# A change to a kernel

A Trainium2 kernel in raw Bass. Each change is traced through the code before it is run; then its result is given, and at the end why.

## The inputs

From the reference program:

~~~python
D_MODEL = 1024
BATCH = 1
SEQ = 256
DEPTH = 2
CTX_LEN = 256
GRID_W = 64
N_BRANCH = 4
BRANCH_W = D_MODEL // N_BRANCH
HEAD_DIM = 64
GDN_HEADS = BRANCH_W // HEAD_DIM
GDN_CHUNK = 64
CONV_K = 5
RET_HEADS = BRANCH_W // HEAD_DIM
RET_CHUNK = 128
GQA_HEADS = BRANCH_W // HEAD_DIM
GQA_KV_HEADS = 2
Q_BLOCK = 128
FNET_GROUPS = 4
FNET_GROUP_DIM = BRANCH_W // FNET_GROUPS
ROPE_THETA = 10000.0
ROPE_FREQS = HEAD_DIM // 4
D_FF = 2816
N_EXPERTS = 8
TOP_K = 2
N_DENSE = (DEPTH + 1) // 2
N_MOE = DEPTH // 2
EPS = 1e-6
A_QKV = 3 * BRANCH_W
A_Z = BRANCH_W
A_AB = 4 * GDN_HEADS
B_W = 4 * BRANCH_W
C_Q = GQA_HEADS * HEAD_DIM
C_KV = 2 * GQA_KV_HEADS * HEAD_DIM
D_W = FNET_GROUPS * FNET_GROUP_DIM
OFF_B = A_QKV + A_Z + A_AB
OFF_C = OFF_B + B_W
OFF_D = OFF_C + C_Q + C_KV
P_IN = OFF_D + D_W
kernel_name = "hybrid_dit_prefix_block"
_drawn_inputs = setup_inputs
def setup_inputs(seed: int = 0) -> dict:
    key = jax.random.key(seed)
    ks = jax.random.split(key, 28)
    f32 = jnp.float32
    D = D_MODEL
    def nrm(k, shape, scale):
        return jax.random.normal(k, shape, f32) * scale
    dt = jnp.exp(jax.random.uniform(ks[10], (DEPTH, 2, GDN_HEADS), f32, math.log(1e-3), math.log(1e-1)))
    ret_base = np.log(-np.log1p(-(2.0 ** (-5.0 - np.arange(RET_HEADS)))))
    return {
        "x": nrm(ks[0], (BATCH, SEQ, D), 1.0),
        "c": nrm(ks[1], (BATCH, D), 1.0),
        "ctx": nrm(ks[2], (BATCH, CTX_LEN, D), 1.0),
        "c_ctx": nrm(ks[3], (D,), 1.0),
        "ada_w": nrm(ks[4], (DEPTH, D, 6 * D), 0.5 * D ** -0.5),
        "ada_b": nrm(ks[5], (DEPTH, 6 * D), 0.02),
        "norm_g": 1.0 + nrm(ks[6], (DEPTH, 4, D), 0.05),
        "w_in": nrm(ks[7], (DEPTH, D, P_IN), D ** -0.5),
        "conv_w": nrm(ks[8], (DEPTH, CONV_K, A_QKV), CONV_K ** -0.5),
        "gdn_a_log": jnp.log(jax.random.uniform(ks[9], (DEPTH, 2, GDN_HEADS), f32, 1.0, 16.0)),
        "gdn_dt_bias": dt + jnp.log(-jnp.expm1(-dt)),
        "gdn_norm_g": 1.0 + nrm(ks[11], (DEPTH, HEAD_DIM), 0.05),
        "ret_log_decay_raw": jnp.asarray(ret_base, dtype=f32) + nrm(ks[12], (DEPTH, 2, RET_HEADS), 0.1),
        "ret_norm_g": 1.0 + nrm(ks[13], (DEPTH, BRANCH_W), 0.05),
        "qk_norm_g": 1.0 + nrm(ks[14], (DEPTH, 2, HEAD_DIM), 0.05),
        "w_branch": nrm(ks[15], (DEPTH, N_BRANCH, BRANCH_W, D), BRANCH_W ** -0.5),
        "w_gate": nrm(ks[16], (DEPTH, N_BRANCH, D, D), D ** -0.5),
        "b_gate": nrm(ks[17], (DEPTH, N_BRANCH, D), 0.02),
        "w_out": nrm(ks[18], (DEPTH, D, D), D ** -0.5),
        "ffn_w1": nrm(ks[19], (N_DENSE, D, D_FF), D ** -0.5),
        "ffn_w3": nrm(ks[20], (N_DENSE, D, D_FF), D ** -0.5),
        "ffn_w2": nrm(ks[21], (N_DENSE, D_FF, D), D_FF ** -0.5),
        "moe_router": nrm(ks[22], (N_MOE, D, N_EXPERTS), D ** -0.5),
        "moe_w1": nrm(ks[23], (N_MOE, N_EXPERTS, D, D_FF), D ** -0.5),
        "moe_w3": nrm(ks[24], (N_MOE, N_EXPERTS, D, D_FF), D ** -0.5),
        "moe_w2": nrm(ks[25], (N_MOE, N_EXPERTS, D_FF, D), D_FF ** -0.5),
    }
def setup_inputs(seed=0):
    import zlib
    import numpy as np
    out = dict(_drawn_inputs(seed))
    spreads = {}
    factors = {'gdn_norm_g': 2.739, 'ret_norm_g': 3.147, 'qk_norm_g': 6.115, 'b_gate': 5.327}
    for name, (base, spread) in spreads.items():
        noise = np.random.default_rng([zlib.crc32(name.encode()), seed]).standard_normal(out[name].shape)
        drawn = base * np.exp(spread * noise) if base else spread * noise
        out[name] = __import__('jax').numpy.asarray(drawn.astype(out[name].dtype))
    for name, factor in factors.items():
        out[name] = (out[name] * factor).astype(out[name].dtype)
    return out
~~~

## The kernel

This version passes the check below. Parts that the changes do not touch are left out, as marked.

~~~python
from collections import namedtuple
from contextlib import ExitStack
import concourse.bass as bass
from concourse import mybir
F32 = mybir.dt.float32
F32R = mybir.dt.float32r
F16 = mybir.dt.float16
I32 = mybir.dt.int32
ACT = mybir.ActivationFunctionType
ALU = mybir.AluOpType
AX = mybir.AxisListType.X
P = 128
D = 1024
KD = D // P
SEQ = 256
TOK = 2 * SEQ
NT = TOK // P
DEPTH = 2
BW = 256
HD = 64
NH = BW // HD
OFF_Z, OFF_AB, OFF_RET, OFF_GQA, OFF_F = 768, 1024, 1040, 2064, 2576
D_FF = 2816
NF = D_FF // P
NE = 8
EPS = 1e-6
CW = 256
MW = 32
# ... lines 29 to 35 left out
CH = 64
HALO = 2
TAPS = 5
C_ID, C_ONE, C_U, C_BU, C_BL, C_BO, C_ROPE, C_FD, C_FT = 0, 128, 256, 384, 512, 640, 768, 896, 1152
# ... lines 40 to 52 left out
A_YT = A_FT + 2 * TOK
A_TR = A_YT + 4 * 2 * TOK
A_END = A_TR + 7168
A_GS = KD * TOK
A_WB = A_GS + 6 * D
# ... lines 58 to 69 stand in the diff
    "gq_sq": 1, "gq_rs": 1, "gq_n": 1, "gq_tp": 4, "gq_T": 4, "gq_s": 16, "gq_max": 16, "gq_e": 16, "gq_pt": 16, "gq_ptc": 16, "gq_o": 16, "gq_on": 16, "gq_yt": 2, "gq_y": 2,
    "rt_oc": 1, "rt_n": 1, "rt_tp": 4, "rt_T": 4, "rt_w": 1, "rt_wm": 8, "rt_wok": 4, "rt_s": 8, "rt_p": 8, "rt_o": 8, "rt_var": 1, "rt_rs": 1, "rt_on": 1, "rt_silu": 1, "rt_yt": 2, "rt_y": 2,
    "cT_mm": 8, "cT_ok": 8, "l2_sq": 1, "l2_rs": 1, "l2_ok": 1, "qk_mm": 4, "qk_ok": 4, "gl_mm": 1, "gl_ok": 1, "gl_e": 1,
    "gd_ng": 2, "gd_D": 4, "gd_E": 4, "gd_Eb": 4, "gd_Em": 1, "gd_kk": 2, "gd_M": 4, "gd_Xp": 2, "gd_Xv": 2, "gd_xt": 4, "gd_XT": 4,
    "gd_A": 4, "gd_R": 1, "gd_q": 2, "gd_k": 1, "qt_mm": 4, "qt_ok": 4,
    "lv_mm1": 20, "lv_T1": 20, "lv_mm2": 20, "lv_X": 20, "u_mm": 4, "u_ok": 4, "w_mm": 2, "w_ok": 2,
    "st_w": 14, "st_v": 14, "st_s": 14, "st_S": 14, "st_o": 16, "st_oc": 8, "st_oa": 8,
# ... lines 77 to 85 stand in the diff
        self.semaphore, self.base, self.raised = semaphore, base, 0
    def __call__(self, n):
# ... lines 88 to 93 left out
def build_program(nc, d, out):
    with ExitStack() as ctx:
# ... lines 96 to 99 left out
        bank = [ctx.enter_context(nc.psum_tensor(f"bank{i}", [P, 512], F32)) for i in range(8)]
# ... lines 101 to 103 left out
        uT = sb("uT", [P, KD, TOK])
        ring = sb("ring", [P, RING, KD * CW])
        arena = sb("arena", [P, A_END])
        colB = sb("colB", [P, 62])
        shift = sb("shift", [P, DEPTH, 2, KD, 2])
        scl = sb("scl", [P, DEPTH, 2, KD, 2])
        gpost = sb("gpost", [P, DEPTH, 2, KD, 2])
        stat = sb("stat", [P, 2, 4 * NT])
        bc = sb("bc", [P, 256 + HD + 2 * HD + 8 + 8 + 8])
# ... lines 113 to 116 left out
        S = sb("S", [P, 2, 2, P])
# ... lines 118 to 120 left out
        rt8 = misc[:, 0:KD * NE].rearrange("p (k e) -> p k e", k=KD)
        iota, pick = misc[:, KD * NE:KD * NE + P], misc[:, KD * NE + P:]
        ident = consts[:, C_ID:C_ID + P]
        ones = consts[:, C_ONE:C_ONE + P]
# ... lines 125 to 130 left out
        def area(at, *shape):
            n = 1
            for x in shape:
                n *= x
            v = arena[:, at:at + n]
            names = "abcd"[:len(shape)]
            if len(shape) == 1:
                return v
            return v.rearrange(f"p ({' '.join(names)}) -> p {' '.join(names)}",
                               **{names[i]: shape[i] for i in range(1, len(shape))})
# ... lines 141 to 154 left out
        GB = area(A_YT, 2, D)
        macc = area(A_YT + 2048, 2, D)
# ... lines 157 to 159 left out
        qtil = area(A_TR + 4096, 2, NT, BW)
        kdec = [area(at, NT, BW) for at in (A_CO + 2048, A_TR + 6144)]
# ... lines 162 to 167 stand in the diff
                    for q in range(2)]
        GB_END = A_YT + 2 * D
        dsp = parts("dsp", arena_at + 4 * GB_END, 3 * D, 3, D)
        x_hi = [nc.alloc_sbuf_tensor_at(f"x_hi{q}", [P, n, TOK], F32R, offset=arena_at + 4 * at)
                for q, (n, at) in enumerate(((6, A_HI), (2, GB_END + 6 * D)))]
        x_lo = nc.alloc_sbuf_tensor_at("x_lo", [P, KD, TOK], F32R, offset=u_at)
        hsp = parts("hsp", arena_at + 4 * A_HI, 3 * TOK, 3, TOK)
# ... lines 175 to 182 left out
        def x_high(k):
            return x_hi[k // 6][:, k % 6, :]
# ... lines 185 to 199 left out
        hid = area(0, NF, TOK)
# ... lines 201 to 215 left out
        misc_in, col_in, c_silu, prm_in = sem("misc_in"), sem("col_in"), sem("c_silu"), [sem("prm0"), sem("prm1")]
# ... lines 217 to 219 left out
        slot_free = sem("slot_free")
# ... lines 221 to 224 left out
            def link(ins):
                n[0] += 1
                ins.then_inc(s, 1)
                eng.wait_ge(s, n[0])
# ... lines 229 to 239 left out
        for l in range(DEPTH):
# ... lines 241 to 255 left out
            if l == 0:
                FFN0 = len(slots)
# ... lines 258 to 293 left out
        class Weights:
            def __init__(self, pe):
                self.pe, self.n = pe, 0
            def take(self):
# ... lines 298 to 303 stand in the diff
            def restore(l):
                sp.wait_ge(*sig[l].m_st(MW))
# ... lines 306 to 310 left out
            for n, (src, shape) in enumerate(slots):
# ... lines 312 to 315 left out
                if n >= RING:
                    sp.wait_ge(slot_free, n - RING + 1)
# ... lines 318 to 320 left out
                if n == WIN_SLOT[1][0] + RING - 1:
                    sp.wait_ge(*sig[0].po_h2(NT))
                    sp.dma_start(h_keep, h[:, 2:4, :]).then_inc(kept, 16)
                if n == 1:
                    sp.dma_start(ident, d["consts"][:, C_ID:C_ID + P]).then_inc(ident_in, 16)
                    sp.dma_start(misc[:, :], d["misc"]).then_inc(misc_in, 16)
                if n == FIRST - 1:
                    sp.dma_start(colB[:, :], d["cols"][0]).then_inc(prm_in[0], 16)
                    sp.dma_start(bc[:, :], d["params"][0].partition_broadcast(P)).then_inc(prm_in[0], 16)
                    sp.dma_start(consts[:, C_ONE:], d["consts"][:, C_ONE:]).then_inc(consts_in, 16)
                    sp.dma_start(halfc[:, :], d["halfc"]).then_inc(consts_in, 16)
            for j in range(LOADS):
                n = MOE0 + j
                sp.wait_ge(slot_free, n - RING + 1)
# ... lines 335 to 337 left out
            for t in range(2):
                sp.wait_ge(*sig[1].po_h2(t + 1))
# ... lines 340 to 342 left out
        def _(pe):
            W = Weights(pe)
            def transpose(dst, src):
                return pe.transpose(dst, src, ident)
            def prenorm_T(g_xs, g_tp, g_ok, tiles):
                pe.wait_ge(*g_xs(len(tiles)))
                for k in range(KD):
                    if k >= 4:
                        pe.wait_ge(*g_ok[k % 2](k // 2 - 1))
# ... lines 352 to 362 stand in the diff
                        at = PER * e
                        for c in range(NF // 2):
# ... lines 365 to 380 left out
                            pe.sem_inc(slot_free, 2)
# ... lines 382 to 506 left out
            for l in range(DEPTH):
# ... lines 508 to 886 left out
                for q in range(MW):
                    g, half = q // 2, q % 2
                    br, b = (3, 2, 1, 0)[g // 4], 4 * (g % 2)
                    pe.wait_ge(*g_wlo(q + 1))
                    if g >= 2 and half == 0:
                        pe.wait_ge(*s.mg_add(2 * g - 2))
# ... lines 893 to 899 left out
                    if half:
                        if g % 4 == 0:
                            pe.wait_ge(branch_in[br], 16 * (l + 1))
                        for m in range(2):
                            c = 2 * (g % 4) + m
                            for k in range(2):
                                mm = pe.matmul(bank[b + 2 + m][:, lo:TOK], wbr[:, (3 - br) % 2, k, P * c:P * (c + 1)],
# ... lines 907 to 936 stand in the diff
                            for m in range(2):
                                n = CW * (k % 4) + P * m
                                for i, (w, x) in enumerate(((0, x_high(k)), (0, x_lo[:, k, :]), (1, x_high(k)))):
                                    mm = pe.matmul(bank[4 * (c % 2) + 2 * j + m][:, :], dsp[w][:, q % 3, n:n + P], x,
                                                   start=(k == 0 and i == 0), stop=(k == KD - 1 and i == 2))
                        mm.then_inc(g_used.up, 1)
                    pe.wait_ge(*s.f_hid(NF))
# ... lines 944 to 950 stand in the diff
                                    mm = pe.matmul(bank[2 * t + hf][:, :], hsp[x][:, f % 3, P * t:P * (t + 1)],
                                                   dsp[w][:, q % 3, 512 * hf:512 * (hf + 1)],
                                                   start=(f == 0 and x == w == 0), stop=(f == NF - 1 and x == 1))
                        mm.then_inc(g_used.up, 1)
                    W.n += 3 * NF // 2
                    pe.wait_ge(*g_used(MW + 3 * NF))
# ... lines 957 to 967 stand in the diff
                    pe.matmul(bank[1][:, 0:NE], tri, msk[:, 0, :], start=True, stop=True)
                    for m, (a, b) in enumerate(((ones, tri), (ones, ones))):
                        c = slice(NE * (m + 1), NE * (m + 2))
                        pe.matmul(bank[1][:, c], a, msk[:, 0, :], start=True, stop=False)
                        mm = pe.matmul(bank[1][:, c], b, msk[:, 1, :], start=False, stop=True)
                    mm.then_inc(s.rlog.up, 1)
# ... lines 974 to 980 left out
        def _(act):
# ... lines 982 to 988 left out
            def ada_copy(u):
                act.wait_ge(slot_free, ADA_SLOT[u] + 1)
                if u >= 2:
                    act.wait_ge(ada_sum, u - 1)
                act.copy(ada_rows[:, u % 2, :], bank[4 + u % 2][:, 0:CW]).then_inc(ada_row, 1)
# ... lines 994 to 1000 left out
            def sparse_experts_act(s):
# ... lines 1002 to 1033 left out
                for e in range(NE):
# ... lines 1035 to 1052 left out
                    act.copy(ysp[0][:, 512:D], bank[5][:, :]).then_inc(a.m_y.up, 1)
                act.wait_ge(*a.f_acc(NE + 1))
            def squares(g, g_h, tiles, at):
                for i, t in enumerate(tiles):
                    act.wait_ge(*g_h(i + 1))
                    square(g, t, i, at)
            def square(g, t, before, at):
# ... lines 1060 to 1067 stand in the diff
                for st in ((0, 1) if len(tiles) == NT else (1,)):
                    ins = act.activation(uT[:, k, SEQ * st:SEQ * (st + 1)], bank[k % 4][:, SEQ * st:SEQ * (st + 1)],
# ... lines 1070 to 1082 stand in the diff
                        if i or hf:
                            act.wait_ge(*g(2 * i + hf))
                        act.activation(area(A_TR + 6144, 512), bank[2 * t + hf][:, :], ACT.Square,
                                       accum_out=stat[:, 1, 2 * t + hf:2 * t + hf + 1]).then_inc(g.up, 1)
            for l in range(DEPTH):
                s = sig[l]
                ctx_out = l < DEPTH - 1
                tiles = list(range(NT)) if ctx_out else [2, 3]
                lo = 0 if ctx_out else SEQ
                g_whi, g_wlo, g_xhi, g_xlo, g_used = s.m_y, s.m_hTs, s.m_sel, s.m_sT, s.m_st
# ... lines 1093 to 1104 left out
                def input_high(k):
                    act.wait_ge(*(s.u_odd if k % 2 else s.u_even)(k // 2 + 1))
# ... lines 1107 to 1123 left out
                for i, c0 in enumerate(c0 for part in WIN[:-1] for c0 in part):
# ... lines 1125 to 1129 left out
                    else:
                        for q in range(2):
# ... lines 1132 to 1140 left out
                            half = b[:, :].rearrange("p (a n) -> p a n", a=2)
# ... lines 1142 to 1145 left out
                            else:
                                per = len(toks) // 2
                                t = toks[per * q]
                                rows, c = (zn, 0) if c0 == OFF_Z else (gqn, c0 - OFF_GQA)
# ... lines 1150 to 1190 left out
                for n, (t, hh) in enumerate(work):
# ... lines 1192 to 1195 left out
                    act.activation(Pb[:, n % 2, 0:keys], bank[n % 2][:, 0:keys], ACT.Exp, bias=small[:, n:n + 1],
                                   scale=HD ** -0.5, accum_out=small[:, 16 + n:17 + n]).then_inc(s.gq_e.up, 1)
# ... lines 1198 to 1275 left out
                for c in range(2):
                    act.wait_ge(*s.gdy_tp(c + 1))
                    act.copy(yT[:, 0, c, lo:TOK], bank[c][:, lo:TOK]).then_inc(s.gdy_ok.up, 1)
# ... lines 1279 to 1282 left out
                def gate(n):
                    br, c = (3, 2, 1, 0)[n // KD], n % KD
                    act.wait_ge(*s.mg_mm(n + 1))
                    if n >= 2:
                        act.wait_ge(*s.mg_add(n - 1))
                    act.activation(area(A_TR, 2, TOK)[:, n % 2, lo:TOK], bank[4 * (n // 2 % 2) + n % 2][:, lo:TOK], ACT.Sigmoid,
                                   bias=colB[:, V_BG + 8 * br + c:V_BG + 8 * br + c + 1]).then_inc(s.mg_sig.up, 1)
# ... lines 1290 to 1294 left out
                for q in range(MW):
# ... lines 1296 to 1299 left out
                    act.copy(gsp[0][:, q % 3, :], half_slot(GATES[l], q)).then_inc(g_whi.up, 1)
                    if q % 2 == 0 and q >= 4:
                        gate(q - 4)
# ... lines 1303 to 1334 stand in the diff
                                act.wait_ge(*g_used(MW + 2 * NF))
                            act.wait_ge(*s.f_hid(f + 1))
                            act.copy(hsp[0][:, f % 3, :], hid[:, f, :]).then_inc(g_xhi.up, 1)
                        if q % 4 == 2 and 6 <= q < 2 * NF + 4:
                            c = (q - 6) // 4
                            act.wait_ge(*g_used(MW + 4 * c + 4))
# ... lines 1341 to 1347 left out
                else:
# ... lines 1349 to 1356 left out
                    for t in range(2):
                        if t:
                            act.wait_ge(*s.po_sq2(t))
                        act.activation(area(A_TR + 6144, D), macc[:, t, :], ACT.Square,
                                       accum_out=stat[:, 1, 10 + t:11 + t]).then_inc(s.po_sq2.up, 1)
                    root(stat[:, 1, 10:12], s.po_ss2, s.po_rs2)
        @block.gpsimd
        def _(pool):
            link = linker(pool, pool_chain)
            for l in range(DEPTH):
                s = sig[l]
                ctx_out = l < DEPTH - 1
# ... lines 1369 to 1422 left out
        def _(v):
# ... lines 1424 to 1426 left out
            def mean_eps(x, n, g_ready):
                v.tensor_scalar(x, x, 1.0 / n, EPS, ALU.mult, ALU.add).then_inc(g_ready.up, 1)
            def inverse(x, g_done):
                v.wait_ge(*g_done(1))
                link(v.reciprocal(x, x))
            def normalise(g_sq, g_ss, g_rs, g_xs, tiles, at):
                v.wait_ge(*g_sq(len(tiles)))
                x = stat[:, 0, at + tiles[0]:at + NT]
                mean_eps(x, D, g_ss)
                inverse(x, g_rs)
                for t in tiles:
                    v.tensor_scalar(xs[:, t, :], h[:, t, :], stat[:, 0, at + t:at + t + 1], None, ALU.mult).then_inc(g_xs.up, 1)
            def evacuate(l, sub, g_tp, g_ok, tiles, k):
                v.wait_ge(*g_tp(k + 1))
                for st in ((0, 1) if len(tiles) == NT else (1,)):
                    ins = v.tensor_scalar(uT[:, k, SEQ * st:SEQ * (st + 1)], bank[k % 4][:, SEQ * st:SEQ * (st + 1)],
# ... lines 1443 to 1451 stand in the diff
                    return x.unsqueeze(2).to_broadcast([P, KD, 2])
                bias = per_stream(ada_col[:, l, KD * part:KD * (part + 1)])
                gain = per_stream(ada_col[:, l, 48 + KD * (2 * sub + (what == 2)):48 + KD * (2 * sub + (what == 2) + 1)])
                rows = rows.rearrange("p (k a) -> p k a", a=2)
                dst = (shift, scl, gpost)[what][:, l, sub]
                if what == 0:
                    return v.tensor_tensor(dst, rows, bias, ALU.add)
                raw = mod_raw[:, l, part - 1]
                link(v.tensor_tensor(raw, rows, bias, ALU.add))
# ... lines 1461 to 1475 stand in the diff
                v.wait_ge(*g_sq(2 * nt))
                ss = stat[:, 1, 0:8].rearrange("p (t a) -> p t a", a=2)
                x = stat[:, 1, 8 + t0:12]
                link(v.tensor_tensor(x, ss[:, t0:NT, 0], ss[:, t0:NT, 1], ALU.add))
                mean_eps(x, D, g_ss)
                inverse(x, g_rs)
                v.wait_ge(*g_gb(nt))
                for t in tiles:
                    for hf in range(2):
                        c = slice(512 * hf, 512 * (hf + 1))
                        link(v.scalar_tensor_tensor(area(A_TR + 512 * hf, 512), bank[2 * t + hf][:, :],
                                                    stat[:, 1, 8 + t:9 + t], GB[:, t // 2, c], ALU.mult, ALU.mult))
                        ins = v.tensor_tensor(h[:, t, c], h[:, t, c], area(A_TR + 512 * hf, 512), ALU.add)
                    ins.then_inc(g_h.up, 1)
# ... lines 1490 to 1597 left out
            for l in range(DEPTH):
# ... lines 1599 to 1917 left out
                v.sem_inc(s.gdy_n.up, 1)
                def merge(n):
# ... lines 1920 to 1927 left out
                    ins.then_inc(s.mg_add.up, 1)
                for q in range(MW):
                    v.wait_ge(*g_whi(q + 1))
                    v.tensor_tensor(gsp[1][:, q % 3, :], half_slot(GATES[l], q), gsp[0][:, q % 3, :],
                                    ALU.subtract).then_inc(g_wlo.up, 1)
                    if q % 2:
                        v.wait_ge(*g_wlo(q + 1))
                        v.sem_inc(slot_free, 1)
# ... lines 1936 to 1972 stand in the diff
                                v.wait_ge(*s.f_sil(f + 1))
                                v.tensor_tensor(hid[:, f, :], sil0[:, f % 2, :], bank[4 * (c % 2) + 2 + f % 2][:, :],
                                                ALU.mult).then_inc(s.f_hid.up, 1)
                    post_add(s.po_sq2, s.po_ss2, s.po_rs2, s.gb_ok2, s.po_h2, tiles)
                    continue
                v.wait_ge(*s.rlog(1))
                lg, pick1, pick2, msk, t_a, t_b = (route[:, i] for i in range(6))
# ... lines 1980 to 1983 left out
                def first_max(scores, m, pick):
                    link(v.tensor_reduce(m, scores, AX, ALU.max))
                    link(v.tensor_tensor(t_a, scores, along(m), ALU.is_equal))
                    link(v.scalar_tensor_tensor(t_b, idx, float(-NE), t_a, ALU.add, ALU.mult))
# ... lines 1988 to 1994 stand in the diff
                link(v.scalar_tensor_tensor(lg, pick1, -3.0e38, lg, ALU.mult, ALU.add))
                first_max(lg, m2, pick2)
                link(v.tensor_tensor(e2, m2, m1, ALU.subtract))
                v.sem_inc(s.rcomb.up, 1)
# ... lines 1999 to 2002 left out
                link(v.tensor_tensor(msk, pick1, pick2, ALU.add))
                v.sem_inc(s.rcomb.up, 1)
                link(v.tensor_tensor(pick1, pick1, along(rr), ALU.mult))
# ... lines 2006 to 2012 stand in the diff
                link(v.memset(rank[:, :, NE:NE + 1], -1.0))
                link(v.tensor_reduce(m1[:, 0:1], bank[1][:, 2 * NE:3 * NE], AX, ALU.max))
                link(v.tensor_scalar(crowded[:, :], m1[:, 0:1], float(P), None, ALU.is_gt))
                v.sem_inc(s.f_hid.semaphore, 2)
                v.sem_inc(s.f_acc.semaphore, 1)
                v.sem_inc(s.rcomb.up, 1)
                dense = v.value_load(crowded[0:1, 0:1], min_val=0, max_val=1)
                with v.If(dense):
                    dense_experts_dve(s, sil)
                    v.sem_inc(dve_chain, 1)
                with v.Else():
                    sparse_experts_dve(again)
                v.wait_ge(*s.po_sq2(2))
                mean_eps(stat[:, 1, 10:12], D, s.po_ss2)
                inverse(stat[:, 1, 10:12], s.po_rs2)
                v.wait_ge(*s.gb_ok2(2))
                for t in range(2):
                    link(v.scalar_tensor_tensor(area(A_TR + D * t, D), macc[:, t, :], stat[:, 1, 10 + t:11 + t], GB[:, 1, :],
                                                ALU.mult, ALU.mult))
                    v.tensor_tensor(h[:, 2 + t, :], h[:, 2 + t, :], area(A_TR + D * t, D), ALU.add).then_inc(s.po_h2.up, 1)
# ... lines 2033 to 2077 left out
def vector_tiles(inputs, iota, pick):
# ... lines 2079 to 2085 left out
    cols = [np.concatenate([columns(inputs[name][l]) for name in ("b_gate", "conv_w")], axis=1) for l in range(DEPTH)]
    params = [np.concatenate([np.asarray(inputs[name][l]).reshape(-1) for name in
# ... lines 2088 to 2107 left out
    up = np.stack([columns(a["ffn_w1"][0]), columns(a["ffn_w3"][0])], axis=1).reshape(NF, P, KD * CW)
# ... lines 2109 to 2131 left out
~~~

## The check

Each version is built for the chip and then run in the instruction-level simulator with its race detector on. The run must end, and the outputs must be finite and agree with the reference within bounds. A version can fail by a data race, a semaphore race, a deadlock, NaN or inf, wrong values, a read of memory that it has not written, or a refusal by the build. The simulator fills memory that was never written with NaN and refuses most reads of bytes that still belong to an earlier tile. The race detector takes semaphore waits and drains, with what follows from them, as order. Queue order serves between TensorE's matmuls and transposes, except in the row-tile case below; on another engine it does not order a compute instruction's write after an earlier compute instruction's read, whatever the distance. It also counts as data races, when nothing orders them, two engines on one PSUM bank and 32-partition quadrant, reads included; two matmuls from different row tiles of one tiling mode into one bank and quadrant; and two Pool instructions in which different Q7 cores both read or both write the same 16 partitions, the cores being counted from each operand's start partition. A wait on an engine's compute instruction covers its earlier compute instructions. Most reads of SBUF or PSUM bytes last written under another tensor's name are refused, padding included.

## Change 1, to the kernel above

~~~diff
--- before.py
+++ after.py
@@ -58,12 +58,12 @@
 A_HI = NF * TOK
 V_BG, V_CONV = 0, 32
 REUSED = ("gq_s", "gq_max", "gq_e", "gq_pt", "gq_ptc", "gq_o", "gq_on")
-FOLLOWS = {"ssq2": "ssq1", "rms2": "rms1", "rs2": "rs1", "xs2": "xs1", "tp2": "tp1", "v_even": "u_even", "v_odd": "u_odd",
+FOLLOWS = {"ssq2": "ssq1", "rms2": "gd_XT", "rs2": "qk_mm", "po_ss1": "qk_ok", "po_rs1": "rt_wok", "xs2": "xs1", "tp2": "tp1", "v_even": "u_even", "v_odd": "u_odd",
            "rt_tp": "gq_tp", "rt_T": "gq_T", "rt_yt": "gq_yt", "rt_y": "gq_y", "rt_rs": "gq_rs",
            "u_mm": "gd_D", "u_ok": "gd_E", "qt_mm": "gd_M", "qt_ok": "gd_Eb", "gd_A": "gd_xt", "w_ok": "gd_ng", "w_mm": "gd_Xv"}
 SIGNALS = {
     "ssq1": 4, "rms1": 1, "rs1": 1, "xs1": 4, "tp1": 8, "u_even": 4, "u_odd": 4,
-    "ssq2": 4, "rms2": 1, "rs2": 1, "xs2": 4, "tp2": 8, "v_even": 4, "v_odd": 4,
+    "ssq2": 4, "rms2": 4, "rs2": 4, "xs2": 4, "tp2": 8, "v_even": 4, "v_odd": 4,
     "x_hi": 8, "x_lo": 8, "w_hi": 22, "w_lo": 22, "w_used": 14, "ab_mm": 1, "ab_cp": 1,
     "pad_ok": 1, "win_mm": 23, "win_ok": 23, "conv_ok": 1, "silu_ok": 6, "ab_x": 1, "prm_e": 1, "ab_e": 1, "ab_ok": 1,
     "fn_mm1": 4, "fn_c": 4, "fn_mm2": 2, "fn_ok": 2,
@@ -77,9 +77,9 @@
     "z_silu": 1, "gdy_sq": 1, "gdy_rs": 1, "gdy_n": 1, "gdy_tp": 2, "gdy_ok": 2,
     "mg_mm": 32, "mg_sig": 32, "mg_add": 32,
     "gb_d1": 4, "gb_m1": 4, "gb_ok1": 4, "gb_d2": 4, "gb_m2": 4, "gb_ok2": 4,
-    "po_mm": 1, "po_sq1": 8, "po_ss1": 1, "po_rs1": 1, "po_h1": 4, "po_sq2": 8, "po_ss2": 1, "po_rs2": 1, "po_h2": 4,
+    "po_mm": 4, "po_sq1": 8, "po_ss1": 4, "po_rs1": 4, "po_h1": 4, "po_sq2": 8, "po_ss2": 1, "po_rs2": 1, "po_h2": 4,
     "f_mm": 0, "f_sil": 22, "f_hid": 22, "f_out": 1, "f_acc": 0, "rlog": 0, "rcomb": 0,
-    "m_hTs": 98, "m_y": 98, "m_sel": 30, "m_st": 98, "m_sT": 30, "y_low": 0,
+    "m_hTs": 98, "m_y": 98, "m_sel": 38, "m_st": 98, "m_sT": 38, "y_low": 0,
 }
 class Signal:
     def __init__(self, semaphore, base):
@@ -162,6 +162,8 @@
         decay_to = gs[:, 11, :, :].rearrange("p t n -> p (t n)").rearrange("p (c t x) -> p c t x", c=2, t=NT)
         xs, junk = area(A_TR, NT, D), area(A_TR + 4096, D)
         accT = area(A_CI, KD, TOK)
+        xs2, tmp2, GB1 = area(A_GS, NT, D), area(A_GS + NT * D, 2, 512), area(A_GS + (NT + 1) * D, 2, D)
+        diag = area(A_TR + 5120, 4, 512)
         arena_at, u_at = nc.lookup_mloc(arena).addr, nc.lookup_mloc(uT).addr
         def parts(name, at, words, *shape):
             return [nc.alloc_sbuf_tensor_at(f"{name}_{'hl'[q]}", [P, *shape], F32R, offset=at + 4 * words * q)
@@ -298,6 +300,14 @@
                 n, self.n = self.n, self.n + 1
                 self.pe.wait_ge(slot_full[n % RING], 16 * (n // RING + 1))
                 return slot_view(n, slots[n][1])
+        PARTS = ([[0, 1], [2, 3]], [[2], [3]])
+        def part_banks(l, g):
+            return 2 * len(PARTS[l][g]) * g
+        def part_rows(l, g, b):
+            n = len(PARTS[l][g])
+            return [(4 // n * b + q, slice(P * n * q, P * n * (q + 1))) for q in range(4 // n)]
+        def part_columns(l, g):
+            return slice(P * PARTS[l][g][0], P * (PARTS[l][g][-1] + 1))
         block = ctx.enter_context(nc.Block())
         @block.sync
         def _(sp):
@@ -352,11 +362,10 @@
                     for t in tiles:
                         last = transpose(bank[k % 4][:, P * t:P * (t + 1)], xs[:, t, P * k:P * (k + 1)])
                     last.then_inc(g_tp.up, 1)
-            def gate_rows(g_d, g_m, g_ok, streams):
+            def gate_rows(g_d, g_m, first, streams):
                 for n in range(2 * len(streams)):
                     pe.wait_ge(*g_d(n + 1))
-                    pe.matmul(bank[4 + n][:, :], ones, area(A_TR + 5120 + 512 * (n % 2), 512),
-                              start=True, stop=True).then_inc(g_m.up, 1)
+                    pe.matmul(bank[first + n][:, :], ones, diag[:, n], start=True, stop=True).then_inc(g_m.up, 1)
             def dense_experts_pe(s):
                 with pe.Fori(0, NE // 2) as i:
                     for e in range(2):
@@ -907,30 +916,65 @@
                                                yT[:, br, k, lo:TOK], start=(k == 0), stop=(k == 1))
                             mm.then_inc(s.mg_mm.up, 1)
                 W.n = GATES[l] + MW // 2
+                streams = [0, 1] if ctx_out else [1]
+                pe.wait_ge(*s.mg_add(MW - 2))
+                gate_rows(s.gb_d1, s.gb_m1, 0, streams)
                 pe.wait_ge(*s.mg_add(MW))
-                gate_rows(s.gb_d1, s.gb_m1, s.gb_ok1, [0, 1] if ctx_out else [1])
-                pe.wait_ge(*s.gb_ok1(4 if ctx_out else 2))
-                for j in range(4):
-                    w = W.take()
-                    for t in tiles:
+                pe.wait_ge(*s.gb_ok1(2 * len(streams)))
+                w_out = [W.take() for j in range(4)]
+                def output_rows(t, some):
+                    for j in some:
                         for k in range(KD):
                             mm = pe.matmul(bank[2 * t + j // 2][:, CW * (j % 2):CW * (j % 2 + 1)],
-                                           accT[:, k, P * t:P * (t + 1)], w[:, k, :], start=(k == 0), stop=(k == KD - 1))
-                    mm.then_inc(slot_free, 1)
-                pe.wait_ge(slot_free, W.n)
-                pe.sem_inc(s.po_mm.up, 1)
-                pe.wait_ge(*s.po_h1(len(tiles)))
-                gate_rows(s.gb_d2, s.gb_m2, s.gb_ok2, [0, 1] if ctx_out else [1])
-                pe.wait_ge(*s.gb_ok2(2 * (2 if ctx_out else 1)))
-                prenorm_T(s.xs2, s.tp2, (s.v_even, s.v_odd), tiles)
-                pe.wait_ge(*s.v_even(4))
-                pe.wait_ge(*s.v_odd(4))
+                                           accT[:, k, P * t:P * (t + 1)], w_out[j][:, k, :], start=(k == 0), stop=(k == KD - 1))
+                    if j == 3:
+                        mm.then_inc(s.po_mm.up, 1)
+                def normalised_T(g):
+                    some = PARTS[l][g]
+                    pe.wait_ge(*s.xs2((g + 1) * len(some)))
+                    for b in range(2 * len(some)):
+                        for k, c in part_rows(l, g, b):
+                            for i, t in enumerate(some):
+                                mm = transpose(bank[part_banks(l, g) + b][:, c.start + P * i:c.start + P * (i + 1)],
+                                               xs2[:, t, P * k:P * (k + 1)])
+                        mm.then_inc(s.tp2.up, 1)
+                for t in tiles[:-1]:
+                    output_rows(t, range(4))
+                if ctx_out:
+                    normalised_T(0)
+                    output_rows(3, range(4))
+                else:
+                    output_rows(3, range(3))
+                    normalised_T(0)
+                    output_rows(3, [3])
+                pe.wait_ge(*s.po_mm(len(tiles)))
+                pe.sem_inc(slot_free, 4)
+                if ctx_out:
+                    pe.wait_ge(*s.v_even(2))
+                    pe.wait_ge(*s.v_odd(2))
+                else:
+                    pe.wait_ge(*s.po_h1(1))
+                gate_rows(s.gb_d2, s.gb_m2, 0 if ctx_out else 4, streams)
+                if not ctx_out:
+                    pe.wait_ge(*s.v_even(1))
+                    pe.wait_ge(*s.v_odd(1))
+                    pe.wait_ge(*s.po_h1(2))
+                def router_logits(t):
+                    for k in range(KD):
+                        mm = pe.matmul(bank[6][:, NE * t:NE * (t + 1)], uT[:, k, SEQ + P * t:SEQ + P * (t + 1)],
+                                       rt8[:, k, :], start=(k == 0), stop=(k == KD - 1))
+                    return mm
+                if not ctx_out:
+                    router_logits(0)
+                normalised_T(1)
+                if ctx_out:
+                    pe.wait_ge(*s.gb_ok2(4))
                 if ctx_out:
                     for q in range(2 * NF):
                         c, j, half = q // 4, q // 2 % 2, q % 2
                         pe.wait_ge(*g_wlo(MW + q + 1))
                         if c == 0:
-                            pe.wait_ge(*g_xlo(4 * half + 4))
+                            pe.wait_ge(*g_xlo(KD + 4 * half + 4))
                         if c >= 2 and q % 4 == 0:
                             pe.wait_ge(*s.f_hid(2 * c - 2))
                         for k in range(4 * half, 4 * half + 4):
@@ -944,7 +988,7 @@
                     for f in range(NF):
                         q = 2 * NF + f
                         pe.wait_ge(*g_wlo(MW + q + 1))
-                        pe.wait_ge(*g_xlo(KD + f + 1))
+                        pe.wait_ge(*g_xlo(2 * KD + f + 1))
                         for t in range(NT):
                             for x, w in ((0, 0), (0, 1), (1, 0)):
                                 for hf in range(2):
@@ -957,11 +1001,9 @@
                     pe.sem_inc(s.f_out.up, 1)
                     pe.wait_ge(*s.po_h2(2))
                 else:
-                    for t in range(2):
-                        for k in range(KD):
-                            mm = pe.matmul(bank[0][:, NE * t:NE * (t + 1)], uT[:, k, SEQ + P * t:SEQ + P * (t + 1)],
-                                           rt8[:, k, :], start=(k == 0), stop=(k == KD - 1))
-                    mm.then_inc(s.rlog.up, 1)
+                    pe.wait_ge(*s.v_even(2))
+                    pe.wait_ge(*s.v_odd(2))
+                    router_logits(1).then_inc(s.rlog.up, 1)
                     pe.wait_ge(*s.rcomb(1))
                     pe.wait_ge(*s.rcomb(3))
                     msk = route[:, 3]
@@ -1060,8 +1102,8 @@
                 if before:
                     act.wait_ge(*g(before))
                 act.activation(junk, h[:, t, :], ACT.Square, accum_out=stat[:, 0, at + t:at + t + 1]).then_inc(g.up, 1)
-            def root(x, g_ready, g_done):
-                act.wait_ge(*g_ready(1))
+            def root(x, g_ready, g_done, n=1):
+                act.wait_ge(*g_ready(n))
                 act.activation(x, x, ACT.Sqrt).then_inc(g_done.up, 1)
             def evacuate(l, sub, g_tp, g_ok, tiles, k):
                 act.wait_ge(*g_tp(k + 1))
@@ -1070,13 +1112,10 @@
                                          ACT.Identity, scale=scl[:, l, sub, k, 1 - st:2 - st],
                                          bias=shift[:, l, sub, k, 1 - st:2 - st])
                 ins.then_inc(g_ok.up, 1)
-            def prenorm_evac(l, sub, g_tp, g_ok, tiles):
-                for k in range(1, KD, 2):
-                    evacuate(l, sub, g_tp, g_ok, tiles, k)
-            def gate_rows(g_m, g_ok, streams):
+            def gate_rows(g_m, g_ok, rows, first, streams):
                 for n in range(2 * len(streams)):
                     act.wait_ge(*g_m(n + 1))
-                    act.copy(GB[:, streams[n // 2], 512 * (n % 2):512 * (n % 2 + 1)], bank[4 + n][:, :]).then_inc(g_ok.up, 1)
+                    act.copy(rows[:, streams[n // 2], 512 * (n % 2):512 * (n % 2 + 1)], bank[first + n][:, :]).then_inc(g_ok.up, 1)
             def post_squares(g, l, tiles):
                 for i, t in enumerate(tiles):
                     for hf in range(2):
@@ -1303,32 +1342,63 @@
                         gate(q - 3)
                 for n in range(MW - 4, MW):
                     gate(n)
-                gate_rows(s.gb_m1, s.gb_ok1, [0, 1] if ctx_out else [1])
-                act.wait_ge(*s.po_mm(1))
-                post_squares(s.po_sq1, l, tiles)
-                root(stat[:, 1, 8 + tiles[0]:12], s.po_ss1, s.po_rs1)
-                squares(s.ssq2, s.po_h1, tiles, 4)
-                root(stat[:, 0, 4 + tiles[0]:4 + NT], s.rms2, s.rs2)
-                gate_rows(s.gb_m2, s.gb_ok2, [0, 1] if ctx_out else [1])
-                prenorm_evac(l, 1, s.tp2, s.v_odd, tiles)
-                if l == 0:
-                    act.wait_ge(*s.v_odd(4))
-                    act.wait_ge(*s.v_even(4))
-                    act.dma_start(colB[:, :], d["cols"][1]).then_inc(prm_in[1], 16)
-                    act.dma_start(bc[:, :], d["params"][1].partition_broadcast(P)).then_inc(prm_in[1], 16)
-                sil = area(A_TR, 2, TOK)
+                streams = [0, 1] if ctx_out else [1]
+                gate_rows(s.gb_m1, s.gb_ok1, GB1, 0, streams)
+                scratch = xs2[:, 3, :]
+                def post_tile(i, t):
+                    act.wait_ge(*s.po_mm(i + 1))
+                    for hf in range(2):
+                        if i or hf:
+                            act.wait_ge(*s.po_sq1(2 * i + hf))
+                        act.activation(scratch[:, 0:512], bank[2 * t + hf][:, :], ACT.Square,
+                                       accum_out=stat[:, 1, 2 * t + hf:2 * t + hf + 1]).then_inc(s.po_sq1.up, 1)
+                def norm_tile(i, t):
+                    root(stat[:, 1, 8 + t:9 + t], s.po_ss1, s.po_rs1, i + 1)
+                    act.wait_ge(*s.po_h1(i + 1))
+                    act.wait_ge(*s.po_sq1(2 * i + 2))
+                    if i:
+                        act.wait_ge(*s.ssq2(i))
+                    act.activation(scratch, h[:, t, :], ACT.Square, accum_out=stat[:, 0, 4 + t:5 + t]).then_inc(s.ssq2.up, 1)
+                    root(stat[:, 0, 4 + t:5 + t], s.rms2, s.rs2, i + 1)
+                def modulate_part(g):
+                    n, st = len(PARTS[l][g]), PARTS[l][g][0] // 2
+                    for b in range(1, 2 * n, 2):
+                        act.wait_ge(*s.tp2(2 * n * g + b + 1))
+                        for k, c in part_rows(l, g, b):
+                            ins = act.activation(uT[:, k, part_columns(l, g)], bank[part_banks(l, g) + b][:, c], ACT.Identity,
+                                                 scale=scl[:, l, 1, k, 1 - st:2 - st], bias=shift[:, l, 1, k, 1 - st:2 - st])
+                        ins.then_inc(s.v_odd.up, 1)
                 if ctx_out:
-                    def ffn_high(half):
-                        for k in range(4 * half, 4 * half + 4):
-                            act.copy(x_high(k), uT[:, k, :]).then_inc(g_xhi.up, 1)
-                    ffn_high(0)
-                    for q in range(3 * NF):
+                    def ffn_high(g):
+                        for k in range(KD):
+                            b = k // 2
+                            act.wait_ge(*(s.v_odd if b % 2 else s.v_even)(2 * g + b // 2 + 1))
+                            act.copy(x_high(k)[:, part_columns(l, g)], uT[:, k, part_columns(l, g)]).then_inc(g_xhi.up, 1)
+                    def ffn_weight(q):
                         act.wait_ge(slot_full[(FFN0 + q // 2) % RING], 16 * ((FFN0 + q // 2) // RING + 1))
                         if q >= 3:
                             act.wait_ge(*g_used(MW + q - 2))
                         act.copy(dsp[0][:, q % 3, :], half_slot(FFN0, q)).then_inc(g_whi.up, 1)
-                        if q == 0:
-                            ffn_high(1)
+                for i, t in enumerate(tiles):
+                    post_tile(i, t)
+                    if i == 2:
+                        modulate_part(0)
+                    norm_tile(i, t)
+                    if i == 2:
+                        ffn_high(0)
+                        ffn_weight(0)
+                        ffn_weight(1)
+                    if i == 0 and not ctx_out:
+                        modulate_part(0)
+                gate_rows(s.gb_m2, s.gb_ok2, GB, 0 if ctx_out else 4, streams)
+                modulate_part(1)
+                sil = area(A_TR, 2, TOK)
+                if ctx_out:
+                    ffn_high(1)
+                    act.dma_start(colB[:, :], d["cols"][1]).then_inc(prm_in[1], 16)
+                    act.dma_start(bc[:, :], d["params"][1].partition_broadcast(P)).then_inc(prm_in[1], 16)
+                    for q in range(2, 3 * NF):
+                        ffn_weight(q)
                         f = q - 2 * NF
                         if f >= 0:
                             if f == 0:
@@ -1443,9 +1513,6 @@
                                           scl[:, l, sub, k, 1 - st:2 - st], shift[:, l, sub, k, 1 - st:2 - st],
                                           ALU.mult, ALU.add)
                 ins.then_inc(g_ok.up, 1)
-            def modulate(l, sub, g_tp, g_ok, tiles):
-                for k in range(0, KD, 2):
-                    evacuate(l, sub, g_tp, g_ok, tiles, k)
             def modulation(l, part, rows):
                 sub, what = part // 3, part % 3
                 def per_stream(x):
@@ -1461,15 +1528,12 @@
                 if what == 1:
                     return v.scalar_tensor_tensor(dst, raw, 1.0, gain, ALU.add, ALU.mult)
                 return v.tensor_tensor(dst, raw, gain, ALU.mult)
-            def gate_diag(l, sub, g_d, g_m, streams):
+            def gate_diag(l, sub, g_d, streams):
                 for n in range(2 * len(streams)):
-                    if n >= 2:
-                        v.wait_ge(*g_m(n - 1))
                     st = streams[n // 2]
                     for q in range(4):
                         k = 4 * (n % 2) + q
-                        ins = v.tensor_scalar(area(A_TR + 5120 + 512 * (n % 2), 4, P)[:, q], ident,
-                                              gpost[:, l, sub, k, 1 - st:2 - st], None, ALU.mult)
+                        ins = v.tensor_scalar(diag[:, n, P * q:P * (q + 1)], ident, gpost[:, l, sub, k, 1 - st:2 - st], None, ALU.mult)
                     ins.then_inc(g_d.up, 1)
             def post_add(g_sq, g_ss, g_rs, g_gb, g_h, tiles):
                 t0, nt = tiles[0], len(tiles)
@@ -1936,37 +2000,78 @@
                     if q % 2 == 0 and q >= 4:
                         merge(q - 4)
                         merge(q - 3)
+                    if q == MW - 6:
+                        gate_diag(l, 0, s.gb_d1, streams)
                 for n in range(MW - 4, MW):
                     merge(n)
-                gate_diag(l, 0, s.gb_d1, s.gb_m1, streams)
+                v.wait_ge(*s.gb_m1(2 * len(streams)))
+                gate_diag(l, 1, s.gb_d2, streams)
+                if l:
+                    link(v.memset(macc[:, :, :], 0.0))
+                v.wait_ge(*s.gb_ok1(2 * len(streams)))
                 v.wait_ge(h_back, 48 if l else 32)
-                post_add(s.po_sq1, s.po_ss1, s.po_rs1, s.gb_ok1, s.po_h1, tiles)
-                gate_diag(l, 1, s.gb_d2, s.gb_m2, streams)
-                normalise(s.ssq2, s.rms2, s.rs2, s.xs2, tiles, 4)
-                modulate(l, 1, s.tp2, s.v_even, tiles)
-                sil = area(A_TR, 2, TOK)
+                def post_tile(i, t):
+                    v.wait_ge(*s.po_sq1(2 * i + 2))
+                    x = stat[:, 1, 8 + t:9 + t]
+                    link(v.tensor_tensor(x, stat[:, 1, 2 * t:2 * t + 1], stat[:, 1, 2 * t + 1:2 * t + 2], ALU.add))
+                    mean_eps(x, D, s.po_ss1)
+                    v.wait_ge(*s.po_rs1(i + 1))
+                    link(v.reciprocal(x, x))
+                    for hf in range(2):
+                        c = slice(512 * hf, 512 * (hf + 1))
+                        link(v.scalar_tensor_tensor(tmp2[:, hf], bank[2 * t + hf][:, :], x, GB1[:, t // 2, c], ALU.mult, ALU.mult))
+                        ins = v.tensor_tensor(h[:, t, c], h[:, t, c], tmp2[:, hf], ALU.add)
+                    ins.then_inc(s.po_h1.up, 1)
+                def norm_tile(i, t):
+                    v.wait_ge(*s.ssq2(i + 1))
+                    x = stat[:, 0, 4 + t:5 + t]
+                    mean_eps(x, D, s.rms2)
+                    v.wait_ge(*s.rs2(i + 1))
+                    link(v.reciprocal(x, x))
+                    v.tensor_scalar(xs2[:, t, :], h[:, t, :], x, None, ALU.mult).then_inc(s.xs2.up, 1)
+                def modulate_part(g):
+                    n, st = len(PARTS[l][g]), PARTS[l][g][0] // 2
+                    for b in range(0, 2 * n, 2):
+                        v.wait_ge(*s.tp2(2 * n * g + b + 1))
+                        for k, c in part_rows(l, g, b):
+                            ins = v.tensor_scalar(uT[:, k, part_columns(l, g)], bank[part_banks(l, g) + b][:, c],
+                                                  scl[:, l, 1, k, 1 - st:2 - st], shift[:, l, 1, k, 1 - st:2 - st], ALU.mult, ALU.add)
+                        ins.then_inc(s.v_even.up, 1)
                 if ctx_out:
-                    def ffn_low(half):
-                        for k in range(4 * half, 4 * half + 4):
-                            v.wait_ge(*g_xhi(k + 1))
-                            v.tensor_tensor(x_lo[:, k, :], uT[:, k, :], x_high(k), ALU.subtract).then_inc(g_xlo.up, 1)
-                    v.wait_ge(*s.v_even(4))
-                    v.wait_ge(*s.v_odd(4))
-                    ffn_low(0)
-                    for q in range(3 * NF):
+                    def ffn_low(g):
+                        for k in range(KD):
+                            v.wait_ge(*g_xhi(KD * g + k + 1))
+                            v.tensor_tensor(x_lo[:, k, part_columns(l, g)], uT[:, k, part_columns(l, g)],
+                                            x_high(k)[:, part_columns(l, g)], ALU.subtract).then_inc(g_xlo.up, 1)
+                    def ffn_weight(q):
                         v.wait_ge(*g_whi(MW + q + 1))
                         v.tensor_tensor(dsp[1][:, q % 3, :], half_slot(FFN0, q), dsp[0][:, q % 3, :],
                                         ALU.subtract).then_inc(g_wlo.up, 1)
-                        if q == 0:
-                            ffn_low(1)
-                        f = q - 2 * NF
-                        if f >= 0:
-                            v.wait_ge(*g_xhi(KD + f + 1))
-                            v.tensor_tensor(hsp[1][:, f % 3, :], hid[:, f, :], hsp[0][:, f % 3, :],
-                                            ALU.subtract).then_inc(g_xlo.up, 1)
                         if q % 2:
                             v.wait_ge(*g_wlo(MW + q + 1))
                             v.sem_inc(slot_free, 1)
+                for i, t in enumerate(tiles):
+                    post_tile(i, t)
+                    if i == 2:
+                        modulate_part(0)
+                    norm_tile(i, t)
+                    if i == 2:
+                        ffn_low(0)
+                        ffn_weight(0)
+                        ffn_weight(1)
+                    if i == 0 and not ctx_out:
+                        modulate_part(0)
+                modulate_part(1)
+                sil = area(A_TR, 2, TOK)
+                if ctx_out:
+                    ffn_low(1)
+                    for q in range(2, 3 * NF):
+                        ffn_weight(q)
+                        f = q - 2 * NF
+                        if f >= 0:
+                            v.wait_ge(*g_xhi(2 * KD + f + 1))
+                            v.tensor_tensor(hsp[1][:, f % 3, :], hid[:, f, :], hsp[0][:, f % 3, :],
+                                            ALU.subtract).then_inc(g_xlo.up, 1)
                         if q % 4 == 2 and 6 <= q < 2 * NF + 4:
                             c = (q - 6) // 4
                             for f in (2 * c, 2 * c + 1):
@@ -1988,7 +2093,7 @@
                     link(v.tensor_reduce(mi, t_b, AX, ALU.min))
                     link(v.tensor_scalar(mi, mi, float(NE), None, ALU.add))
                     link(v.tensor_tensor(pick, idx, along(mi), ALU.is_equal))
-                link(v.tensor_copy(lg, bank[0][:, 0:2 * NE].rearrange("p (t e) -> p t e", t=2)))
+                link(v.tensor_copy(lg, bank[6][:, 0:2 * NE].rearrange("p (t e) -> p t e", t=2)))
                 first_max(lg, m1, pick1)
                 link(v.tensor_scalar(t_a, pick1, -1.0, 1.0, ALU.mult, ALU.add))
                 link(v.tensor_tensor(lg, lg, t_a, ALU.mult))
@@ -2006,7 +2111,6 @@
                 link(v.tensor_tensor(pick2, pick2, along(e2), ALU.mult))
                 link(v.memset(comb[:, :, 0:1], 0.0))
                 link(v.tensor_tensor(comb[:, :, 1:NE + 1], pick1, pick2, ALU.add))
-                link(v.memset(macc[:, :, :], 0.0))
                 v.wait_ge(*s.rlog(2))
                 link(v.tensor_tensor(rank[:, :, 0:NE], bank[1][:, 0:2 * NE].rearrange("p (t e) -> p t e", t=2), msk, ALU.mult))
                 link(v.tensor_scalar(rank[:, :, 0:NE], rank[:, :, 0:NE], -1.0, None, ALU.add))
~~~

### Trace

1. Hunks in order.
 - `FOLLOWS`/`SIGNALS`: `rms2`, `rs2`, `po_ss1`, `po_rs1` get other semaphores and count 4. `po_mm` becomes 4, `m_sel`/`m_sT` 38.
 - New areas `xs2`, `tmp2`, `GB1`, `diag`; helpers `PARTS`, `part_banks`, `part_rows`, `part_columns`.
 - PE: gate rows go to banks 0.. early, four weight slots are held together, output goes tile by tile, transposes come in two parts, router logits move to bank 6.
 - ACT and DVE: per-tile square, root, add, normalise and modulate; the FFN input split is by columns; FFN weights 0 and 1 are split early.
 - DVE: `gate_diag` at q = 26, the `macc` memset is earlier, `lg` reads bank 6.

2. Addresses in words. `A_GS` = 4096, `A_WB` = 10240, `A_HI` = 11264. `xs2` is 4096..8192, `tmp2` 8192..9216, `GB1` 9216..11264. `diag` is A_TR+5120..A_TR+7168, ending exactly at `A_END`. `x_hi[0]` is 11264..14336 and `x_hi[1]` is A_TR+4096..5120, since GB_END+6D = A_YT+8192. Neither touches `GB1` or `diag`.

3. Does `xs2`/`GB1` overwrite live gate splits or branch weights? ACT writes `GB1` after `gate(31)`, which waits `mg_mm(32)`, PE's last gate work. DVE's `tmp2` and `xs2` writes follow `gb_ok1`. ACT's scratch follows `po_mm`. The last readers of the old contents are finished.

4. Diag. DVE writes all four (at layer 1 two) at q = 26. The second set follows `v.wait_ge(*s.gb_m1(2 * len(streams)))`, so PE has read the first. The old code wrote only A_TR+5120..6144 in this phase, later; the `merge` temporaries are left out, so a clash there cannot be judged.

5. Gate-row banks. PE waits `mg_add(30)`, covering n up to 29. Units 30 and 31 are group 15, with b = 4, so banks 0..3 are free. Outputs wait `mg_add(32)` and `gb_ok1`, so output into banks 0..7 is safe.

6. Layer 0, tiles 0..3. Outputs of tiles 0, 1, 2 fill banks 0..5. `normalised_T(0)` waits `xs2(2)`, which follows DVE's reads of banks 0..3, themselves after ACT's squares. It gives k = 2b, 2b+1 in bank b, columns 0:256 and 256:512. Tile 3 goes to banks 6 and 7. Gate rows in banks 0..3 wait `v_even(2)` and `v_odd(2)`. Part 1 uses banks 4..7 after `xs2(4)`. FFN c = 0 waits `gb_ok2(4)`; c = 1 comes after `g_xlo(16)`, behind every modulation read. DVE takes even banks and ACT odd ones, so they do not share one.

7. Layer 1. Outputs are banks 4..7. Part 0 uses banks 0 and 1, four k each; part 1 uses 2 and 3. Gate rows enter 4 and 5 after `po_h1(1)`, router logits bank 6 after `po_h1(2)`. Logits 0 wait `v_even(1)` and `v_odd(1)`, which cover all eight k; logits 1 wait (2). Logits 0 are complete before logits 1 clears the bank's bits, and the PSUM page says only bits are cleared. The dropped `gb_ok2` wait is covered by `v_odd(2)`, a later ACT instruction.

8. Counts. Layer 0: tp2 = 4+4, v_even = 2+2, xs2 = 4, `po_sq1` = 8, `g_xhi` = 16+22 = 38, `g_xlo` the same. These equal the table, so layer 1 bases hold. Layer 1 raises only tp2 4 and v_even 2. Any unseen layer 1 wait for `v_even(4)` would hang, but the printed waits are all reduced.

9. Semaphore sharing. `rms2` and `rs2` stand in `SIGNALS` before `gd_XT` and `qk_mm`, unlike the other followers. The constructor is left out, so whether order matters is open. In time the branch signals end long before these start.

10. Is there a cycle? ACT and DVE at i = 2 need `tp2`, which needs only `xs2(2)`. PE's tile 3 needs nothing more. At layer 1 `xs2(1)` precedes ACT's `modulate_part(0)`, and `po_mm(2)` needs neither engine again. No cycle appears.

11. Ring. PE holds four slots and gives `sem_inc(slot_free, 4)` after `po_mm(4)`; DVE's `ffn_weight(1)` adds 1 at i = 2. Could the 1 come before the 4? With w0 the first output slot, before the 4 the count is w0. Slot FFN0 = w0+4 loads at w0+5-RING. With RING at least 5 the increments would be unordered; with RING = 3 `W.take` would hang; with 4 FFN0's load itself waits for PE's increment. RING is left out. The arena reaches at least 14336+4096+1024+4096+7168 words, about 120 KiB if nothing else lies between. `uT` and `h` add 32 KiB, and constants and small tensors more. Convolution buffers probably push the arena near 128 KiB, which leaves room for about four 8 KiB slots, not five.

12. Same-engine order. ACT's scratch rewrites are separated by `po_sq1`/`ssq2` waits. DVE's `tmp2` rewrite follows `ssq2(i+1)`, itself after `po_h1(i+1)`. `xs2[:, 3]` is written by DVE only after `ssq2` and `rs2` of tile 3, ACT's last scratch use. The statistic columns are handed over by waits each way.

13. Aliasing of `x_lo` on `uT`. `ffn_low(0)` writes columns 0:256 as `x_lo`; part 1 writes 256:512 as `uT` and only those are read as `uT` afterwards. The in-place subtraction follows `g_xhi(KD*g+k+1)`. Names stay consistent.

14. `colB`/`bc` loads come after `ffn_high(1)`, which waits every `v_even` and `v_odd` to 4, so the old guard survives. `macc` (A_YT+2048..4096) is cleared after `gb_m1`, which follows PE's last `yT` read.

15. Weighing. No printed line gives a certain fault. The riskiest access is the early `slot_free` increment beside four held slots, closed only if RING is 4, by SP's `sp.wait_ge(slot_free, n - RING + 1)`. Next come the follower order and unseen layer 1 waits. The forecast is a pass, and a semaphore race would be the likeliest failure otherwise.

Verdict before the run: it passes the check (chance of passing: 68 in 100).

### Result

The version failed with a data race.

~~~text
RaceCondition: Single-core race (core 0)
WRITE(ring) without proper synchronization with prior op READ(ring) which is PE instruction #4006, but this WRITE is only synchronized with PE instructions through #4005. The current op is SDMA packets on HWDGE queue of SP (qSPDynamicHW) engines 0,1,2,3,4,5,6,7,8,9,10,11,12,13,14,15 (#90 on engine 0).
Prior Instruction I-5459 :  PE Matmult out=[dt.float32@bank6_set:[[512, 128], [1, 256]]] in=[dt.float32@ring_set+8192:[[12288, 128], [1, 256]], dt.float32@arena_set+384:[[25648, 128], [1, 128]]] start_tensor_calc=True stop_tensor_calc=False tile_size=(128, 128) tile_position=(0, 0) 
Current Instruction I-249 :  SP DMACopy wait:S[slot_free]>=77 out=[dt.float32@ring_set+8192:[[12288, 128], [1, 2048]]] in=[dt.float32@in_ffn_tiles_dram_set+524288:[[2048, 128], [1, 2048]]] queue=qSPDynamicHW mode=Copy oob_is_err=True cce_op=AluOpType.bypass single_packet=False ant_dge_precooked=True  update:S[slot_full4]+=16
~~~

## Trying a fix

Step 11 found this fault but left RING open. The message's row of 12288 elements over 2048 gives RING = 6. SP's `S[slot_free]>=77` is load 82 into slot 4; bank6 at column 0 is tile 3, `w_out[0]`, load 76. DVE's early increment makes 77 before PE's four. It must follow them.

~~~diff
--- before.py
+++ after.py
@@ -2050,4 +2050,6 @@
                         if q % 2:
                             v.wait_ge(*g_wlo(MW + q + 1))
+                            if q == 1:
+                                v.wait_ge(slot_free, FFN0)
                             v.sem_inc(slot_free, 1)
                 for i, t in enumerate(tiles):
~~~

Before PE's increment the count is 76 and after it `FFN0` = 80, so DVE's release now follows both tile 3's reads and the increment of four; a wait on `po_mm` alone would leave the two increments unordered. PE's tile 3 needs only `xs2(2)`, raised before DVE blocks, and load 80 needs only 75, so no cycle appears. Layer 1 has no early release. What remains is a second hidden fault, likely in left-out uses of the banks or the reordered semaphores. Chance of passing: 77 in 100.

The patched version passed the check.

The patched version passed, which confirms the missing order of DVE's release after PE's; it was not run on a chip. The patch cures the fault and keeps both early splits. It gives up little: DVE's next work, `post_tile(3, 3)`, needs tile 3's squares and so `po_mm(4)` anyway. The forecast's "second hidden fault" did not show, and the printed layer 1 code has no such early release to mend.

## Why change 1 failed

The rule comes from the code: a bare count says how many slots are free, not which. Before the change, DVE's first FFN release came after `post_add`, whose squares waited for `po_mm`, and PE raised that only after `pe.wait_ge(slot_free, W.n)`. A chip could be harmed (not run): the overview page says engines synchronize only through semaphores, so the DMA can replace weights still being read.

The trace in hindsight. Step 11 found the place and asked the right question: "With RING at least 5 the increments would be unordered". It then dismissed the case with a guess at space, "room for about four 8 KiB slots, not five". Its own figures do not support that: the SBUF page gives about 208 KiB usable, and less the trace's 128 for the arena and 32 for `uT` and `h` this leaves 48 KiB, or six slots before small tensors, whose size the trace never summed. The message puts the arena row at 25648 words, about 100 KiB, so the sum of 120 KiB and the guess of 128 KiB were also false. The printed increments of DVE at i = 2 and of PE after tile 3 had nothing between them, which is unsafe for any RING above 4.

Step 15 carried the guess into "closed only if RING is 4" and forecast a pass. It also named the fallback a semaphore race; the detector reported the data race on `ring`. The patched version passed with one added wait, so the steps' other open points did not fail the check.

To carry over. When a change holds several ring slots longer and lets another engine consume a later slot early, check that the shared free counter cannot be raised for the later slot before the held ones. Do the count with the real ring depth.
